# Adaptively modulated state-space mixer with a sixteen-expert routed feed-forward layer

A Trainium2 kernel in raw Bass, and a series of changes to it. Each change is traced through the code, then its result is given.

The kernel runs a state-space mixing stage on 384 tokens and then a routed feed-forward layer over `NE` = 16 experts, with each engine's program written out and ordered by named semaphores. For each expert, Pool loads 96 slot entries into `gidx` and gathers rows of `h2_d` into `xg`; PE transposes them through `ps[5]` and `ps[6]`, and DVE copies them into `xgT`. PE multiplies by the gate and up weights that SP streams into `ring`, ACT and DVE form the gated product, and PE transposes it and multiplies by the down weights into `ps[3]` and `ps[4]`. ACT and DVE evict the result into `yrow` and count the evictions in `y_ev`, after which Pool scatters `yrow` into `y2_d` and counts the send in `y_sent`. If some expert has more than `CAP` tokens, further rounds run; at the end PE spreads the final gains into PSUM, and DVE combines, normalises and hands the rows to SP for storing.

## The inputs

The reference program's inputs, by name, type and shape:

~~~text
x_prompt: float32 [1, 128, 1024]
x_sample: float32 [1, 256, 1024]
c: float32 [1, 1024]
state_ssm_re: float32 [1, 1, 2, 64, 64]
state_ssm_im: float32 [1, 1, 2, 64, 64]
c_ctx: float32 [1024]
norm_mix: float32 [1, 1024]
norm_ffn: float32 [1, 1024]
w_ada: float32 [1, 1024, 6144]
b_ada: float32 [1, 6144]
ssm_w_in: float32 [1, 1024, 1024]
ssm_lam_re: float32 [1, 2, 64, 64]
ssm_lam_im: float32 [1, 2, 64, 64]
ssm_log_dt: float32 [1, 2, 64]
ssm_b_re: float32 [1, 2, 64, 64, 16]
ssm_b_im: float32 [1, 2, 64, 64, 16]
ssm_c_re: float32 [1, 2, 64, 16, 64]
ssm_c_im: float32 [1, 2, 64, 16, 64]
ssm_d: float32 [1, 1024]
ssm_w_glu: float32 [1, 1024, 2048]
fnet_w_out: float32 [0, 1024, 1024]
router_w: float32 [1024, 16]
router_b: float32 [16]
moe_w_gate: float32 [1, 16, 1024, 1024]
moe_w_up: float32 [1, 16, 1024, 1024]
moe_w_down: float32 [1, 16, 1024, 1024]
norm_final: float32 [1024]
~~~

## The kernel

This version passes the check below. Parts that the changes do not touch are left out, as marked.

~~~python
from contextlib import ExitStack
import math
import concourse.bass as bass
from concourse import mybir
F32 = mybir.dt.float32
I32 = mybir.dt.int32
U32 = mybir.dt.uint32
ALU = mybir.AluOpType
ACT = mybir.ActivationFunctionType
AX = mybir.AxisListType
P = 128
D = 1024
KT = D // P
T_CTX, T_LAT = 128, 256
T = T_CTX + T_LAT
NT = T // P
G, GS, NS = 64, 16, 64
GP = G // 2
DG = 2 * GP
L = 4
CC, CL = T_CTX // L, T_LAT // L
C = CC + CL
CX = C + 1
SLOTS = CX + 1
NP_V = L + 1
NE, NGRP, EPG = 16, 4, 4
FE = 1024
CAP = 96
TT = CAP // 32
ROUNDS = T // CAP
EPS = 1e-6
OOB = 1 << 20
UNIT = 2048
NU = 12
MAGIC = 12582912.0
# ... lines 36 to 41 left out
PI_SAFE = 3.1415925
EXP_C = [1.0 / 5040, 1.0 / 720, 1.0 / 120, 1.0 / 24, 1.0 / 6, 0.5, 1.0]
def build(nc, x_prompt, x_sample, c, state_re, state_im, c_ctx, norm_mix, norm_ffn, w_ada, b_ada,
          w_in, lam_re, lam_im, log_dt, b_re, b_im, c_re, c_im, ssm_d, w_glu, router_w, router_b,
          w_gate, w_up, w_down, norm_final, y_prompt, y_sample, new_re, new_im):
    h2_d = nc.dram_tensor("h2_scratch", [T, D], F32, kind="Internal").ap()
    y2_d = nc.dram_tensor("y2_scratch", [2 * T, D], F32, kind="Internal").ap()
    list_d = nc.dram_tensor("slot_list", [NE * T, 2], I32, kind="Internal").ap()
    ctx = ExitStack()
    with ctx:
        def sb(name, shape, dt=F32):
            return ctx.enter_context(nc.sbuf_tensor(name, shape, dt))
        def sem(name):
            return ctx.enter_context(nc.semaphore(name))
        ring = sb("ring", [P, NU, UNIT])
        sreg = sb("sreg", [P, 2 * SLOTS * DG])
        vreg = sb("vreg", [P, 2 * DG * NP_V * GS])
        tmat = sb("tmat", [P, GP, L * GS])
        ada = sb("ada", [P, 3, 512])
        gains = sb("gains", [P, 512])
        ident = sb("ident", [P, P])
        bsel = sb("bsel", [P, 2, P])
        a4r = sb("a4r", [P, DG])
        a4i = sb("a4i", [P, 2, DG])
        h0 = sb("h0", [P, P])
        silu_c = sb("silu_c", [P, KT, 32])
        stat = sb("stat", [P, 16])
        scan_t = sb("scan_t", [P, 2, 2, P])
        cmb = sb("cmb", [P, 2, NT])
        dtab = sb("dtab", [P, 2, 8])
        i16 = sb("i16", [P, GS])
        sloti = sb("sloti", [P, 2, NT], U32)
        cmax = sb("cmax", [P, 1])
        cmaxi = sb("cmaxi", [P, 1], I32)
        gidx = sb("gidx", [P, 2], U32)
        sidx = sb("sidx", [P, 2], U32)
        pool_tick = sb("pool_tick", [1, 2])
        tab = tmat[:, :, :].rearrange("p g n -> p (g n)").rearrange("p (n g) -> p n g", g=DG)
        dskip = scan_t[:, :, :, :].rearrange("p a b n -> p (a b n)")[:, 0:256].rearrange(
            "p (a q h) -> p a q h", a=2, q=8)
        fins = scan_t[:, :, :, :].rearrange("p a b n -> p (a b n)")[0:2 * GP, 0:2 * P].rearrange(
            "p (d n) -> p d n", d=2)
        ada_w = ring[:, 0:2, :]
        uT = ring[:, 0:2, :].rearrange("p a b -> p (a b)")[:, 0:GP * CX].rearrange("p (g c) -> p g c", c=CX)
        w_pow = ring[:, 2:4, :].rearrange("p a (g k h) -> p a g k h", k=L, h=GS)
        u_c = ring[:, 2:4, :].rearrange("p a b -> p (a b)").rearrange("p (g i h) -> p g i h", i=L, h=GS)
# ... lines 88 to 90 left out
        S = sreg[:, :].rearrange("p (d c r g) -> p d c r g", d=2, c=SLOTS, r=2)
        off = [0]
        def cut(region, n):
            a = region[:, off[0]:off[0] + n]
            off[0] += n
            return a
# ... lines 97 to 112 left out
        V = vreg[:, :].rearrange("p (g r k h) -> p g r k h", r=2, k=NP_V, h=GS)
# ... lines 114 to 141 left out
        y2c = ring[:, 4:7, :].rearrange("p a b -> p (a b)").rearrange("p (k t n) -> p k t n", k=2, t=NT)
        m_out = h2
        ps = [ctx.enter_context(nc.psum_tensor(f"ps{i}", [P, 512], F32)) for i in range(8)]
        ld_cond, ld_x, ld_lam, ld_bc, ld_rows, ld_dtab = (sem(n) for n in (
            "ld_cond", "ld_x", "ld_lam", "ld_bc", "ld_rows", "ld_dtab"))
        ld_ada = [sem(f"ld_ada{i}") for i in range(2)]
        ld_win, ld_tmat, ld_glu, ld_xagain, ld_route, ld_y2 = (sem(n) for n in (
            "ld_win", "ld_tmat", "ld_glu", "ld_xagain", "ld_route", "ld_y2"))
        ld_unit = [sem(f"ld_unit{u}") for u in range(NU)]
        pool_zero, pool_const, pool_late = (sem(n) for n in ("pool_zero", "pool_const", "pool_late"))
        pe_tr, pe_ada, pe_bc, pe_w, pe_mod, pe_hT, pe_u, pe_uT, pe_k, pe_p, pe_y, pe_fin, pe_yT = (
            sem(n) for n in ("pe_tr", "pe_ada", "pe_bc", "pe_w", "pe_mod", "pe_hT", "pe_u", "pe_uT",
                             "pe_k", "pe_p", "pe_y", "pe_fin", "pe_yT"))
        pe_glu, pe_g1, pe_mod2, pe_h2T, pe_logit, pe_pos, pe_g2 = (sem(n) for n in (
            "pe_glu", "pe_g1", "pe_mod2", "pe_h2T", "pe_logit", "pe_pos", "pe_g2"))
        act_silu, act_sq, act_rt, act_trig, act_bc, act_pt, act_hT, act_u, act_uT, act_p, act_gelu = (
            sem(n) for n in ("act_silu", "act_sq", "act_rt", "act_trig", "act_bc", "act_pt", "act_hT",
                             "act_u", "act_uT", "act_p", "act_gelu"))
        act_yT, act_sig, act_h2T, act_score, act_fin, act_h0 = (sem(n) for n in (
            "act_yT", "act_sig", "act_h2T", "act_score", "act_fin", "act_h0"))
        dve_done = sem("dve_done")
        dve_dt, dve_trig, dve_bbar, dve_cs, dve_w, dve_v, dve_ms, dve_ada, dve_h, dve_k, dve_uT, dve_p = (
            sem(n) for n in ("dve_dt", "dve_trig", "dve_bbar", "dve_cs", "dve_w", "dve_v", "dve_ms",
                             "dve_ada", "dve_h", "dve_k", "dve_uT", "dve_p"))
        dve_h0, dve_scan, dve_x1, dve_h2, dve_mask, dve_slot, dve_cmax, dve_x2, dve_out = (sem(n) for n in (
            "dve_h0", "dve_scan", "dve_x1", "dve_h2", "dve_mask", "dve_slot", "dve_cmax", "dve_x2", "dve_out"))
        st_list, st_h2, st_out, st_scatter = (sem(n) for n in ("st_list", "st_h2", "st_out", "st_scatter"))
        unit_free, ld_idx, ld_xg, xt_ps, xt_ev, silu_done, prod_done, at_ps, at_ev, y_ev, ld_sidx, y_sent = (
            sem(n) for n in ("unit_free", "ld_idx", "ld_xg", "xt_ps", "xt_ev", "silu_done", "prod_done",
                             "at_ps", "at_ev", "y_ev", "ld_sidx", "y_sent"))
        ticks = [sem("gather_tick"), sem("send_tick")]
        flat_s = sreg[:, :]
        FS = 2 * SLOTS * DG
        def chunk_states(d0, slot0, dslot, swap):
            first = slot0 * DG + (GP if swap else 0)
            return bass.AP(flat_s.tensor, flat_s.offset + first,
                           [[FS, P], [(SLOTS + dslot) * DG, 2], [-GP if swap else GP, 2], [1, GP]])
        def lam_rows(a):
            return a.rearrange("a d (g i) s -> (a d g) (i s)", i=2)
        block = ctx.enter_context(nc.Block())
        @block.sync
        def _(sp):
            def ada_piece(n):
                b, k = divmod(n, KT)
                if n >= 2:
                    sp.wait_ge(pe_ada, n - 1)
                sp.dma_start(ada_w[:, n % 2, :],
                             w_ada[0, k * P:(k + 1) * P, b * UNIT:(b + 1) * UNIT]).then_inc(ld_ada[n % 2], 16)
            for t in range(NT):
                src = x_prompt[0] if t == 0 else x_sample[0, (t - 1) * P:t * P, :]
                sp.dma_start(x_sb[:, t, :], src).then_inc(ld_x, 16)
            for n in range(KT):
                ada_piece(n)
# ... lines 195 to 218 left out
            for t in range(NT):
                src = x_prompt[0] if t == 0 else x_sample[0, (t - 1) * P:t * P, :]
                sp.dma_start(x1[:, t, :], src).then_inc(ld_xagain, 16)
            sp.dma_start(rw, router_w.rearrange("(k p) e -> p k e", p=P)).then_inc(ld_route, 16)
            sp.dma_start(rb, router_b.rearrange("(a e) -> a e", a=1).broadcast_to((P, NE))).then_inc(ld_route, 16)
            sp.dma_start(gfin, norm_final.rearrange("(a e) -> a e", a=1).broadcast_to((P, D))).then_inc(ld_route, 16)
            def load_unit(u, e):
                if u < KT:
                    for h, w in enumerate((w_gate, w_up)):
                        sp.dma_start(ring[:, u, h * D:(h + 1) * D],
                                     w[0, bass.ds(e, 1), u * P:(u + 1) * P, :].rearrange("a p n -> (a p) n")
                                     ).then_inc(ld_unit[u], 16)
                else:
                    for h in range(2):
                        k = 2 * (u - KT) + h
                        sp.dma_start(ring[:, u, h * D:(h + 1) * D],
                                     w_down[0, bass.ds(e, 1), k * P:(k + 1) * P, :].rearrange("a p n -> (a p) n")
                                     ).then_inc(ld_unit[u], 16)
            sp.wait_ge(pe_glu, 12)
            for u in range(NU):
                load_unit(u, 0)
            with sp.Fori(1, NE) as e:
                for u in range(NU):
                    sp.wait_ge(unit_free, e * NU + (u + 1 - NU))
                    load_unit(u, e)
            sp.wait_ge(y_sent, 16 * NE)
            v = sp.value_load(cmaxi[0:1, 0:1], min_val=0, max_val=T)
            with sp.If(v > CAP):
                with sp.Fori(1, ROUNDS) as r:
                    with sp.Fori(0, NE) as e:
                        for u in range(NU):
                            sp.wait_ge(unit_free, r * (NE * NU) + e * NU + (u + 1 - NU))
                            load_unit(u, e)
                sp.wait_ge(y_sent, 16 * NE * ROUNDS)
            sp.nop()
            for k in range(2):
                sp.dma_start(y2c[:, k, :, :], y2_d[k * T:(k + 1) * T, :].rearrange("(t p) n -> p t n", p=P)
                             ).then_inc(ld_y2, 16)
            for t in range(NT):
                sp.wait_ge(dve_out, t + 1)
                dst = y_prompt[0] if t == 0 else y_sample[0, (t - 1) * P:t * P, :]
                sp.dma_start(dst, yo[:, t, :]).then_inc(st_out, 16)
            sp.wait_ge(st_out, 16 * (4 + NT))
            sp.wait_ge(st_h2, 16 * NT)
            sp.wait_ge(st_list, 16)
            sp.wait_ge(st_scatter, 16 * 2 * NT)
        @block.gpsimd
        def _(pool):
            n = [0]
            def after(ins):
                n[0] += 1
                ins.then_inc(pool_const, 1)
                pool.wait_ge(pool_const, n[0])
# ... lines 272 to 288 left out
            def late(ins):
                n[0] += 1
                ins.then_inc(pool_late, 1)
                pool.wait_ge(pool_late, n[0])
# ... lines 293 to 312 left out
            pool.wait_ge(dve_slot, 1)
            for k in range(2):
                for t in range(NT):
                    pool.indirect_dma_start(out=list_d, out_offset=bass.IndirectOffsetOnAxis(
                        ap=sloti[:, k, t:t + 1], axis=0), in_=tokv[:, k, t, :], in_offset=None,
                        bounds_check=NE * T - 1, oob_is_err=False).then_inc(st_scatter, 16)
            pool.wait_ge(st_scatter, 16 * 2 * NT)
            pool.wait_ge(st_h2, 16 * NT)
            pool.wait_ge(dve_cmax, 1)
            last_token = pool.to_reg(T - 1)
            last_row = pool.to_reg(2 * T - 1)
            def carry_waits(which, before):
                pool.wait_ge(ticks[which], before)
                pool.tensor_tensor(pool_tick[:, which:which + 1], ident[0:1, 0:1], ident[0:1, 0:1], ALU.mult
                                   ).then_inc(ticks[which], 1)
            def gather(base, nth, used):
                pool.wait_ge(ld_xg, nth * 16)
                pool.dma_start(gidx[0:CAP, :], list_d[bass.ds(base, CAP), :].bitcast(U32)).then_inc(ld_idx, 16)
                pool.wait_ge(ld_idx, nth * 16 + 16)
                if used is not None:
                    pool.wait_ge(xt_ps, used)
                carry_waits(0, nth)
                pool.indirect_dma_start(out=xg[0:CAP, :], out_offset=None, in_=h2_d,
                                        in_offset=bass.IndirectOffsetOnAxis(ap=gidx[0:CAP, 0:1], axis=0),
                                        bounds_check=last_token, oob_is_err=False).then_inc(ld_xg, 16)
            def send(base, it):
                pool.dma_start(sidx[0:CAP, :], list_d[bass.ds(base, CAP), :].bitcast(U32)).then_inc(ld_sidx, 16)
                pool.wait_ge(ld_sidx, it * 16 + 16)
                pool.wait_ge(y_ev, it * 12 + 12)
                carry_waits(1, it)
                pool.indirect_dma_start(out=y2_d, out_offset=bass.IndirectOffsetOnAxis(
                    ap=sidx[0:CAP, 1:2], axis=0), in_=yrow[0:CAP, :], in_offset=None,
                    bounds_check=last_row, oob_is_err=False).then_inc(y_sent, 16)
                pool.wait_ge(y_sent, it * 16 + 16)
            gather(0, 0, None)
            with pool.Fori(0, NE - 1) as e:
                gather(e * T + T, e + 1, e + 1)
                send(e * T, e)
            send((NE - 1) * T, NE - 1)
            v = pool.value_load(cmaxi[0:1, 0:1], min_val=0, max_val=T)
            with pool.If(v > CAP):
                with pool.Fori(1, ROUNDS) as r:
                    gather(r * CAP, r * NE, r * NE)
                    with pool.Fori(0, NE - 1) as e:
# ... lines 357 to 361 left out
        def _(act):
# ... lines 363 to 391 left out
            act.wait_ge(pe_tr, 2)
            act.activation(h0[:], ps[4][:, 0:P], ACT.Copy).then_inc(act_h0, 1)
            braw = t2[:, 0:2 * DG * GS].rearrange("p (r g h) -> p r g h", r=2, h=GS)
            for m in range(4):
# ... lines 396 to 402 left out
            for m in range(4):
# ... lines 404 to 406 left out
                act.activation(cs3[:, 1, :, 4 * m:4 * m + 4], src[:, 1], ACT.Copy, scale=-1.0)
                act.activation(cs3[:, 2, :, 4 * m:4 * m + 4], src[:, 0], ACT.Copy, scale=-1.0).then_inc(act_bc, 1)
            act.wait_ge(ld_x, 16 * NT)
            for t in range(NT):
# ... lines 411 to 424 left out
            for m in range(2 * NT):
                t, k0 = m // 2, 4 * (m % 2)
                act.wait_ge(pe_hT, m + 1)
                act.activation(hT[:, k0:k0 + 4, t * P:(t + 1) * P],
                               ps[4 + m % 2][:, :].rearrange("p (k n) -> p k n", k=4), ACT.Copy).then_inc(act_hT, 1)
            for m in range(8):
                i, half = m // 2, m % 2
# ... lines 432 to 435 left out
            for m in range(0, 8, 2):
                act.wait_ge(pe_uT, m + 1)
                src = ps[4 + m % 4][:, 0:4 * C].rearrange("p (g c) -> p g c", c=C)
                act.activation(uT[:, 4 * m:4 * m + 4, 0:CC], src[:, :, 0:CC], ACT.Copy)
                act.activation(uT[:, 4 * m:4 * m + 4, CC + 1:CX], src[:, :, CC:C], ACT.Copy).then_inc(act_uT, 1)
            for m in range(32):
                d, g0 = m // 16, 2 * (m % 16)
# ... lines 443 to 446 left out
                act.activation(S[0:64, d, 1 - d:1 - d + CX, :, g0:g0 + 2].rearrange("p c r g -> p g r c"),
                               ps[2 * (m % 4)][0:64, 0:4 * CX].rearrange("p (g r c) -> p g r c", g=2, r=2),
                               ACT.Copy).then_inc(act_p, 1)
            for d in range(2):
                act.wait_ge(pe_fin, d + 1)
                act.activation(fins[:, d, :], ps[6 + d][0:2 * GP, 0:P], ACT.Copy).then_inc(act_fin, 1)
            for m in range(8):
                gb, i = m // 2, m % 2
# ... lines 455 to 458 left out
            for k in range(KT):
                act.wait_ge(pe_yT, k + 1)
                src = ps[4 + k % 4][:, 0:L * CX].rearrange("p (i c) -> p c i", i=L)
                dst = yT[:, k, :].rearrange("p (c i) -> p c i", i=L)
                act.activation(dst[:, 0:CC, :], src[:, 0:CC, :], ACT.Copy)
                act.activation(dst[:, CC:C, :], src[:, CC + 1:CX, :], ACT.Copy).then_inc(act_yT, 1)
            for m in range(6):
                act.wait_ge(pe_glu, 2 * m + 2)
# ... lines 467 to 472 left out
                    act.wait_ge(act_sq, NT + t)
                act.activation(yrow, x1[:, t, :], ACT.Square, accum_out=stat[:, t:t + 1]).then_inc(act_sq, 1)
            act.wait_ge(dve_ms, 2)
            act.activation(stat[:, 4:4 + NT], stat[:, 4:4 + NT], ACT.Sqrt).then_inc(act_rt, 1)
            for m in range(2 * NT):
                t, k0 = m // 2, 4 * (m % 2)
                act.wait_ge(pe_h2T, m + 1)
                act.activation(h2T[:, k0:k0 + 4, t * P:(t + 1) * P],
                               ps[4 + m % 2][:, :].rearrange("p (k n) -> p k n", k=4), ACT.Copy).then_inc(act_h2T, 1)
                if m % 2:
                    act.wait_ge(dve_h2, t + 1)
                    act.dma_start(h2_d[t * P:(t + 1) * P, :], h2[:, t, :]).then_inc(st_h2, 16)
            act.wait_ge(pe_logit, NT)
            act.activation(route[:, 0], ps[6][:, 0:NT * NE].rearrange("p (t e) -> p t e", t=NT), ACT.Sigmoid
                           ).then_inc(act_score, 1)
            def expert(it):
                for t in range(TT):
                    act.wait_ge(unit_free, it * NU + KT)
                    act.activation(sg[:, t, :], ps[t][:, 0:256], ACT.Silu).then_inc(silu_done, 1)
                act.wait_ge(at_ps, it * TT + 2)
                act.activation(aT[:, 0:2, :, :], ps[7][:, :].rearrange("p (t c n) -> p t c n", t=2, c=2), ACT.Copy
                               ).then_inc(at_ev, 1)
                act.wait_ge(at_ps, it * TT + 3)
                act.activation(aT[:, 2, :, :], ps[4][:, 256:512].rearrange("p (c n) -> p c n", c=2), ACT.Copy
                               ).then_inc(at_ev, 1)
                act.wait_ge(unit_free, it * NU + NU)
                act.wait_ge(y_sent, it * 16)
                for t in range(TT):
                    for j in range(2):
                        src = ps[3 + t // 2][32 * j:32 * j + 32, 256 * (t % 2):256 * (t % 2) + 256]
                        act.activation(yrow[32 * t:32 * t + 32, 256 * j:256 * j + 256], src, ACT.Copy
                                       ).then_inc(y_ev, 1)
            act.wait_ge(dve_cmax, 1)
            with act.Fori(0, NE) as e:
                expert(e)
            v = act.value_load(cmaxi[0:1, 0:1], min_val=0, max_val=T)
# ... lines 509 to 513 left out
            for t in range(NT):
                act.wait_ge(dve_x2, t + 1)
                act.activation(h2[:, t, :], x1[:, t, :], ACT.Square, accum_out=stat[:, t:t + 1]).then_inc(act_sq, 1)
                act.wait_ge(dve_ms, 3 + t)
                act.activation(stat[:, 4 + t:5 + t], stat[:, 4 + t:5 + t], ACT.Sqrt).then_inc(act_rt, 1)
        @block.tensor
        def _(pe):
            def ada_piece(n):
                b, k = divmod(n, KT)
                pe.wait_ge(ld_ada[n % 2], 16 * (n // 2 + 1))
                for j in range(4):
                    last = pe.matmul(ps[b][32 * j:32 * j + 32, :], silu_c[:, k, :],
                                     ada_w[:, n % 2, j * 512:(j + 1) * 512], start=(k == 0), stop=(k == KT - 1))
                last.then_inc(pe_ada, 1)
            def spread(bank, b, j, cond):
                return pe.matmul(bank[:, :], bsel[32 * j:32 * j + 32, cond, :], ada[32 * j:32 * j + 32, b, :],
                                 start=True, stop=True)
            pe.wait_ge(pool_const, 11)
            pe.wait_ge(ld_cond, 32)
            pe.transpose(ps[3][:, 0:16], rows[0:16, :], ident[0:16, 0:16]).then_inc(pe_tr, 1)
            pe.wait_ge(ld_lam, 16 * 5)
            pe.wait_ge(dve_dt, 1)
            pe.transpose(ps[4][:, 0:P], hnat, ident[:])
            pe.transpose(ps[7][:, 0:P], lnat, ident[:])
            pe.transpose(ps[7][:, P:P + DG], dtexp[0:DG, :], ident[0:DG, 0:DG]).then_inc(pe_tr, 1)
            pe.wait_ge(ld_bc, 16 * 6)
            for m in range(8):
# ... lines 541 to 595 left out
            for m in range(8):
                if m >= 4:
                    pe.wait_ge(act_uT if m % 2 == 0 else dve_uT, (m - 4) // 2 + (1 if m % 2 == 0 else 2))
                for g in range(4 * m, 4 * m + 4):
                    src = u_c[0:C, 2 * g:2 * g + 2, :, :].rearrange("p i j h -> p (i j h)")
# ... lines 601 to 669 left out
            for m in range(6):
                t, half = m // 2, m % 2
                if m in (0, 2):
                    if m:
                        pe.wait_ge(dve_x1, 2)
                    spread(ps[6], 1, 0, m // 2)
                    spread(ps[7], 1, 1, m // 2).then_inc(pe_g1, 1)
                if m >= 2:
                    pe.wait_ge(dve_x1, m - 1)
# ... lines 679 to 685 left out
            for cond in range(2):
                if cond:
                    pe.wait_ge(dve_h2, 1)
                for b in range(2):
                    spread(ps[b], 2, b, cond)
                    last = spread(ps[2 + b], 1, 2 + b, cond)
                last.then_inc(pe_mod2, 1)
            for m in range(2 * NT):
                t, k0 = m // 2, 4 * (m % 2)
                pe.wait_ge(dve_h2, t + 1)
                if m >= 2:
                    pe.wait_ge(act_h2T, m - 1)
                for k in range(k0, k0 + 4):
                    last = pe.transpose(ps[4 + m % 2][:, (k % 4) * P:(k % 4 + 1) * P],
                                        h2[:, t, k * P:(k + 1) * P], ident[:])
                last.then_inc(pe_h2T, 1)
            pe.wait_ge(act_h2T, 6)
            pe.wait_ge(ld_route, 48)
            for t in range(NT):
# ... lines 705 to 710 left out
            for t in range(NT + 1):
                out = ps[7][:, t * NE:(t + 1) * NE]
                for u in range(min(t + 1, NT)):
                    last = pe.matmul(out, tri[:, 0 if u == t else 1, :], route[:, 20, u, :],
                                     start=(u == 0), stop=(u == min(t, NT - 1)))
            last.then_inc(pe_pos, 1)
            def transpose_x(nth):
                pe.wait_ge(ld_xg, nth * 16 + 16)
                for k in range(KT):
                    bank, col = (ps[5], k) if k < 5 else (ps[6], k - 5)
                    last = pe.transpose(bank[:, col * CAP:(col + 1) * CAP], xg[0:CAP, k * P:(k + 1) * P],
                                        ident[0:CAP, 0:CAP])
                last.then_inc(xt_ps, 1)
            def expert(it, last_of_round):
                pe.wait_ge(xt_ev, it * 2 + 2)
                pe.wait_ge(prod_done, it * TT)
                for k in range(KT):
                    pe.wait_ge(ld_unit[k], it * 32 + 32)
                    w = ring[:, k, :].rearrange("p (a n) -> p a n", a=2)
                    for t in range(TT):
                        for j in range(4):
                            last = pe.matmul(ps[t][32 * j:32 * j + 32, :], xgT[:, k, 32 * t:32 * t + 32],
                                             w[:, :, 256 * j:256 * j + 256], start=(k == 0), stop=(k == KT - 1))
                    last.then_inc(unit_free, 1)
                if not last_of_round:
                    transpose_x(it + 1)
                for t in range(TT):
                    pe.wait_ge(prod_done, it * TT + (t + 1))
                    if t == 2:
                        pe.wait_ge(y_ev, it * 12)
                    for c2 in range(2):
                        out = ps[7][:, 256 * t + P * c2:256 * t + P * c2 + P] if t < 2 else \
                            ps[4][:, 256 + P * c2:256 + P * c2 + P]
                        last = pe.transpose(out, act_a[:, t, c2 * P:(c2 + 1) * P], ident[:])
                    last.then_inc(at_ps, 1)
                pe.wait_ge(at_ev, it * 2 + 2)
                pe.wait_ge(y_ev, it * 12)
                for kk in range(KT):
                    j, c2 = kk // 2, kk % 2
                    if c2 == 0:
                        pe.wait_ge(ld_unit[KT + j], it * 32 + 32)
                    for t in range(TT):
                        for dj in range(4):
                            last = pe.matmul(ps[3 + t // 2][32 * dj:32 * dj + 32, 256 * (t % 2):256 * (t % 2) + 256],
                                             aT[:, t, c2, 32 * j:32 * j + 32],
                                             ring[:, KT + j, c2 * D + 256 * dj:c2 * D + 256 * dj + 256],
                                             start=(kk == 0 and t != 1), stop=(kk == KT - 1),
                                             skip_group_check=True)
                    if c2 == 1:
                        last.then_inc(unit_free, 1)
# ... lines 761 to 766 left out
            with pe.If(v > CAP):
                with pe.Fori(1, ROUNDS) as r:
                    transpose_x(r * NE)
                    with pe.Fori(0, NE - 1) as e:
                        expert(r * NE + e, False)
                    expert(r * NE + NE - 1, True)
            pe.nop()
            for cond in range(2):
                for b in range(2):
                    last = spread(ps[(5, 0)[cond] + b], 2, 2 + b, cond)
            last.then_inc(pe_g2, 1)
        @block.vector
        def _(dve):
            n = [0]
            def step(ins, wait=True):
                n[0] += 1
                ins.then_inc(dve_done, 1)
                if wait:
                    dve.wait_ge(dve_done, n[0])
# ... lines 786 to 789 left out
            X, N_, R_, Q_ = (tab[:, i, :] for i in (0, 1, 2, 3))
            LR, LI, DT, MAG = (tab[:, i, :] for i in (9, 10, 11, 12))
# ... lines 792 to 796 left out
            def exp_of(out):
                step(ts(N_, X, LOG2E, MAGIC, ALU.mult, ALU.add))
                step(ts(N_, N_, -MAGIC, None, ALU.add))
                step(ts(N_, N_, -126.0, 127.0, ALU.max, ALU.min))
                step(stt(R_, N_, -LN2_HI, X, ALU.mult, ALU.add))
                step(stt(R_, N_, -LN2_LO, R_, ALU.mult, ALU.add))
                step(ts(R_, R_, -88.0, 1.0, ALU.max, ALU.min))
                step(ts(Q_, R_, EXP_C[0], None, ALU.mult))
                for coef in EXP_C[1:]:
                    step(stt(Q_, Q_, coef, R_, ALU.add, ALU.mult))
# ... lines 807 to 811 left out
            TH = tab[:, 13, :]
# ... lines 813 to 825 left out
            WR = tab[:, 14:18, :].rearrange("p n g -> p (n g)").rearrange("p (g k) -> p g k", k=L)
            WI = tab[:, 18:22, :].rearrange("p n g -> p (n g)").rearrange("p (g k) -> p g k", k=L)
            VR = tab[:, 22:27, :].rearrange("p n g -> p (n g)").rearrange("p (g k) -> p g k", k=NP_V)
            VI = tab[:, 27:32, :].rearrange("p n g -> p (n g)").rearrange("p (g k) -> p g k", k=NP_V)
            AR, AI = tab[:, 4, :], tab[:, 5, :]
# ... lines 831 to 833 left out
            PR, PI_ = tab[:, 7, :], tab[:, 8, :]
# ... lines 835 to 854 left out
            NR, DEN, FR, FI = tab[:, 6, :], tab[:, 13, :], tab[:, 7, :], tab[:, 8, :]
# ... lines 856 to 870 left out
            def over_h(a):
                return a.rearrange("p (g a) -> p g a", a=1).to_broadcast((P, DG, GS))
# ... lines 873 to 881 left out
            def outer(out, tmp, pr, pi, three, r, g, nk):
                def powers(a):
                    return a[:, g, :].rearrange("p g (k a) -> p g k a", a=1).to_broadcast((P, GP, nk, GS))
                def rep(a):
                    return a[:, g, :].rearrange("p g (a h) -> p g a h", a=1).to_broadcast((P, GP, nk, GS))
                step(tt(out, powers(pr), rep(three[0]), ALU.mult), False)
                step(tt(tmp, powers(pi), rep(three[1]), ALU.mult))
                return tt(out, out, tmp, ALU.add)
# ... lines 890 to 900 left out
            def v_part(d, r):
                g = slice(d * GP, (d + 1) * GP)
                outer(V[:, g, r], tmp_v, VR, VI, (cs3[:, r], cs3[:, 1 + r]), r, g, NP_V).then_inc(dve_v, 1)
                dve.wait_ge(dve_v, 2 * d + r + 1)
# ... lines 905 to 907 left out
            def ada_rows(b):
                dve.wait_ge(pe_ada, KT * (b + 1))
                step(tt(ada[:, b, :], ps[b][:, :], ada[:, b, :], ALU.add))
                if b == 0:
                    stt(ada[64:P, 0, :], ada[64:P, 0, :], 1.0, gains[64:P, :], ALU.add, ALU.mult).then_inc(dve_ada, 1)
                elif b == 2:
                    stt(ada[0:64, 2, :], ada[0:64, 2, :], 1.0, gains[0:64, :], ALU.add, ALU.mult).then_inc(dve_ada, 1)
                else:
                    dve.sem_inc(dve_ada, 1)
# ... lines 917 to 919 left out
            step(dve.reciprocal(stat[:, 4:4 + NT], stat[:, 4:4 + NT]))
            def modulate(t, src, dst, mod, done):
                dve.wait_ge(mod, 1 if t == 0 else 2)
                for b in range(2):
                    c2 = slice(512 * b, 512 * b + 512)
                    step(stt(dst[:, t, c2], src[:, t, c2], stat[:, 4 + t:5 + t], ps[b][:, :], ALU.mult, ALU.mult),
                         b == 1)
                step(tt(dst[:, t, 0:512], dst[:, t, 0:512], ps[2][:, :], ALU.add))
                tt(dst[:, t, 512:D], dst[:, t, 512:D], ps[3][:, :], ALU.add).then_inc(done, 1)
# ... lines 929 to 945 left out
            for m in range(1, 8, 2):
                dve.wait_ge(pe_uT, m + 1)
                src = ps[4 + m % 4][:, 0:4 * C].rearrange("p (g c) -> p g c", c=C)
                step(cp(uT[:, 4 * m:4 * m + 4, 0:CC], src[:, :, 0:CC]), False)
                cp(uT[:, 4 * m:4 * m + 4, CC + 1:CX], src[:, :, CC:C]).then_inc(dve_uT, 2 if m == 1 else 1)
            for m in range(4):
                i, mq = m // 2, m % 2
# ... lines 953 to 973 left out
            for k in range(CL - 1):
# ... lines 975 to 985 left out
                for x in range(2):
                    for st in live:
                        tb = scan_t[:, st, x, :].rearrange("p (d r g) -> p d r g", d=2, r=2)
                        to = chunk_states(0, f[st] + 1, b[st] - 1 - f[st] - 1, False)
                        dve.wait_ge(dve_done, mark[st] - (1 - x) if x == 0 else max(prev[st], mark[st]))
                        step(tt(to, to, tb, ALU.add), False)
                        prev[st] = n[0]
# ... lines 993 to 995 left out
            for m in range(6):
                t, half = m // 2, m % 2
                c2 = slice(512 * half, 512 * half + 512)
                dve.wait_ge(act_sig, m + 1)
                dve.wait_ge(pe_g1, 1 if t == 0 else 2)
                step(tt(prod, sig, ps[2 * (m % 2)][:, :], ALU.mult))
                step(tt(prod, prod, ps[6 + half][:, :], ALU.mult))
# ... lines 1003 to 1013 left out
            def over_e(a):
                return a.to_broadcast((P, NT, NE))
# ... lines 1016 to 1024 left out
            def per_group(a, i):
                return a.rearrange("p t (g m) -> p t g m", g=NGRP)[:, :, :, i]
# ... lines 1027 to 1030 left out
            def first_max(val, m1, key, rk, shape, out):
                step(dve.tensor_reduce(m1, val, AX.X, ALU.max))
                step(tt(key, val, m1.to_broadcast(shape), ALU.is_equal))
                step(tt(key, key, rk, ALU.mult))
                step(dve.tensor_reduce(m1, key, AX.X, ALU.max))
                step(tt(out, key, m1.to_broadcast(shape), ALU.is_equal))
# ... lines 1037 to 1067 left out
            ins.then_inc(dve_slot, 1)
            def evict_x(nth):
                dve.wait_ge(xt_ps, nth + 1)
                cp(xgT[:, 0:5, :], ps[5][:, 0:5 * CAP].rearrange("p (k n) -> p k n", k=5)).then_inc(xt_ev, 1)
                cp(xgT[:, 5:8, :], ps[6][:, 0:3 * CAP].rearrange("p (k n) -> p k n", k=3)).then_inc(xt_ev, 1)
            def expert(it, last_of_round):
                for t in range(TT):
                    dve.wait_ge(silu_done, it * TT + (t + 1))
                    tt(act_a[:, t, :], sg[:, t, :], ps[t][:, 256:512], ALU.mult).then_inc(prod_done, 1)
                if not last_of_round:
                    evict_x(it + 1)
                dve.wait_ge(unit_free, it * NU + NU)
                dve.wait_ge(y_sent, it * 16)
                for t in range(TT):
                    for j in range(2, 4):
                        src = ps[3 + t // 2][32 * j:32 * j + 32, 256 * (t % 2):256 * (t % 2) + 256]
                        cp(yrow[32 * t:32 * t + 32, 256 * j:256 * j + 256], src).then_inc(y_ev, 1)
            evict_x(0)
            with dve.Fori(0, NE - 1) as e:
                expert(e, False)
            expert(NE - 1, True)
            v = dve.value_load(cmaxi[0:1, 0:1], min_val=0, max_val=T)
            with dve.If(v > CAP):
                with dve.Fori(1, ROUNDS) as r:
                    evict_x(r * NE)
                    with dve.Fori(0, NE - 1) as e:
                        expert(r * NE + e, False)
                    expert(r * NE + NE - 1, True)
            dve.nop()
            dve.wait_ge(ld_y2, 32)
            dve.wait_ge(pe_g2, 1)
            for t in range(NT):
                g = 5 if t == 0 else 0
                step(ts(m_out[:, t, :], y2c[:, 0, t, :], cmb[:, 0, t:t + 1], None, ALU.mult))
                step(stt(m_out[:, t, :], y2c[:, 1, t, :], cmb[:, 1, t:t + 1], m_out[:, t, :], ALU.mult, ALU.add))
                for b in range(2):
                    c2 = slice(512 * b, 512 * b + 512)
                    step(tt(m_out[:, t, c2], m_out[:, t, c2], ps[g + b][:, :], ALU.mult), b == 1)
                tt(x1[:, t, :], x1[:, t, :], m_out[:, t, :], ALU.add).then_inc(dve_x2, 1)
                dve.wait_ge(act_sq, 2 * NT + t + 1)
                ts(stat[:, 4 + t:5 + t], stat[:, t:t + 1], 1.0 / D, EPS, ALU.mult, ALU.add).then_inc(dve_ms, 1)
                dve.wait_ge(act_rt, 3 + t)
                step(dve.reciprocal(stat[:, 4 + t:5 + t], stat[:, 4 + t:5 + t]))
                stt(yo[:, t, :], x1[:, t, :], stat[:, 4 + t:5 + t], gfin, ALU.mult, ALU.mult).then_inc(dve_out, 1)
_INS = ["x_prompt", "x_sample", "c", "state_ssm_re", "state_ssm_im", "c_ctx", "norm_mix", "norm_ffn",
# ... lines 1113 to 1115 left out
_OUTS = [("y_prompt", (1, T_CTX, D)), ("y_sample", (1, T_LAT, D)),
         ("new_re", (1, 1, 2, G, NS)), ("new_im", (1, 1, 2, G, NS))]
def kernel(**inputs):
# ... lines 1119 to 1123 left out
    for name in _INS:
        a = np.ascontiguousarray(inputs[name])
        arrays[f"in_{name}"] = a
        args.append(nc.dram_tensor(f"in_{name}", a.shape, mybir.dt.from_np(a.dtype), kind="ExternalInput").ap())
    for name, shape in _OUTS:
        args.append(nc.dram_tensor(f"out_{name}", shape, F32, kind="ExternalOutput").ap())
# ... lines 1130 to 1133 left out
~~~

## The check

Each version is built for the chip and then run in the instruction-level simulator with its race detector on. The run must end, and the outputs must be finite and agree with the reference within bounds. A version can fail by a data race (a PSUM bank conflict among them), a semaphore race, a deadlock, NaN or inf, wrong values, a read of memory that it has not written, or a refusal by the build. The simulator fills memory that was never written with NaN and refuses most reads of bytes that still belong to an earlier tile.

## Change 1, to the kernel above

This one passes the check and is taken as given; some later changes start from it.

~~~diff
--- before.py
+++ after.py
@@ -169,7 +169,8 @@
         unit_free, ld_idx, ld_xg, xt_ps, xt_ev, silu_done, prod_done, at_ps, at_ev, y_ev, ld_sidx, y_sent = (
             sem(n) for n in ("unit_free", "ld_idx", "ld_xg", "xt_ps", "xt_ev", "silu_done", "prod_done",
                              "at_ps", "at_ev", "y_ev", "ld_sidx", "y_sent"))
-        ticks = [sem("gather_tick"), sem("send_tick")]
+        y_free = sem("y_free")
+        ticks = [sem("gather_tick"), sem("send_tick"), y_free]
         flat_s = sreg[:, :]
         FS = 2 * SLOTS * DG
         def chunk_states(d0, slot0, dslot, swap):
~~~

## Change 2, to the kernel above

~~~diff
--- before.py
+++ after.py
@@ -75,7 +75,6 @@
         cmaxi = sb("cmaxi", [P, 1], I32)
         gidx = sb("gidx", [P, 2], U32)
         sidx = sb("sidx", [P, 2], U32)
-        pool_tick = sb("pool_tick", [1, 2])
         tab = tmat[:, :, :].rearrange("p g n -> p (g n)").rearrange("p (n g) -> p n g", g=DG)
         dskip = scan_t[:, :, :, :].rearrange("p a b n -> p (a b n)")[:, 0:256].rearrange(
             "p (a q h) -> p a q h", a=2, q=8)
@@ -169,7 +168,6 @@
         unit_free, ld_idx, ld_xg, xt_ps, xt_ev, silu_done, prod_done, at_ps, at_ev, y_ev, ld_sidx, y_sent = (
             sem(n) for n in ("unit_free", "ld_idx", "ld_xg", "xt_ps", "xt_ev", "silu_done", "prod_done",
                              "at_ps", "at_ev", "y_ev", "ld_sidx", "y_sent"))
-        ticks = [sem("gather_tick"), sem("send_tick")]
         flat_s = sreg[:, :]
         FS = 2 * SLOTS * DG
         def chunk_states(d0, slot0, dslot, swap):
@@ -321,17 +319,12 @@
             pool.wait_ge(dve_cmax, 1)
             last_token = pool.to_reg(T - 1)
             last_row = pool.to_reg(2 * T - 1)
-            def carry_waits(which, before):
-                pool.wait_ge(ticks[which], before)
-                pool.tensor_tensor(pool_tick[:, which:which + 1], ident[0:1, 0:1], ident[0:1, 0:1], ALU.mult
-                                   ).then_inc(ticks[which], 1)
             def gather(base, nth, used):
                 pool.wait_ge(ld_xg, nth * 16)
                 pool.dma_start(gidx[0:CAP, :], list_d[bass.ds(base, CAP), :].bitcast(U32)).then_inc(ld_idx, 16)
                 pool.wait_ge(ld_idx, nth * 16 + 16)
                 if used is not None:
                     pool.wait_ge(xt_ps, used)
-                carry_waits(0, nth)
                 pool.indirect_dma_start(out=xg[0:CAP, :], out_offset=None, in_=h2_d,
                                         in_offset=bass.IndirectOffsetOnAxis(ap=gidx[0:CAP, 0:1], axis=0),
                                         bounds_check=last_token, oob_is_err=False).then_inc(ld_xg, 16)
@@ -339,7 +332,6 @@
                 pool.dma_start(sidx[0:CAP, :], list_d[bass.ds(base, CAP), :].bitcast(U32)).then_inc(ld_sidx, 16)
                 pool.wait_ge(ld_sidx, it * 16 + 16)
                 pool.wait_ge(y_ev, it * 12 + 12)
-                carry_waits(1, it)
                 pool.indirect_dma_start(out=y2_d, out_offset=bass.IndirectOffsetOnAxis(
                     ap=sidx[0:CAP, 1:2], axis=0), in_=yrow[0:CAP, :], in_offset=None,
                     bounds_check=last_row, oob_is_err=False).then_inc(y_sent, 16)
~~~

The change removes `pool_tick`, the `ticks` semaphores and `carry_waits`, so the indirect DMAs in `gather` and `send` directly follow their waits. Two things are to be checked: whether the gather into `xg` is still ordered after the `ld_idx` and `xt_ps` waits, and whether the scatter from `yrow` is still ordered after the `ld_sidx` and `y_ev` waits.

Pass `nth` of `gather` first waits for `ld_xg` at `nth * 16`, so the previous gather has landed before `gidx` is reloaded. The load adds 16, and `pool.wait_ge(ld_idx, nth * 16 + 16)` asks for the full count. `xt_ps` is raised by the last of the eight transposes that read `xg`, and matmuls complete in program order, so `xt_ps` at `nth` means that `xg` has been read `nth` times. The Trainium skill's DMA page places a wait on the issuing sequencer, before dispatch; the gather is the next Pool instruction and starts behind both waits.

In `send`, `ld_sidx` must reach `it * 16 + 16` and `y_ev` must reach `it * 12 + 12`. ACT evicts j = 0, 1 and DVE j = 2, 3 over three tiles, which gives 6 + 6 = 12. Both engines hold expert `it` behind `wait_ge(y_sent, it * 16)`, so no eviction of expert `it + 1` can fill the count early. The scatter follows these waits with all twelve blocks of `yrow` in place, and the closing wait on `y_sent` protects `sidx`.

Verdict: it passes the check.

Result: the version passed the check.

## Change 3, on top of change 1

~~~diff
--- before.py
+++ after.py
@@ -339,7 +339,7 @@
             def send(base, it):
                 pool.dma_start(sidx[0:CAP, :], list_d[bass.ds(base, CAP), :].bitcast(U32)).then_inc(ld_sidx, 16)
                 pool.wait_ge(ld_sidx, it * 16 + 16)
-                pool.wait_ge(y_ev, it * 12 + 12)
+                pool.wait_ge(y_ev, it * 12 + 24)
                 carry_waits(1, it)
                 pool.indirect_dma_start(out=y2_d, out_offset=bass.IndirectOffsetOnAxis(
                     ap=sidx[0:CAP, 1:2], axis=0), in_=yrow[0:CAP, :], in_offset=None,
~~~

The change raises the `y_ev` count that `send` waits for from `it * 12 + 12` to `it * 12 + 24`. Two things are to be checked: whether `y_ev` can reach `it * 12 + 24` before `y_sent` counts send `it`, and whether `yrow` holds exactly the rows of expert `it` when the indirect DMA of `send` reads it.

Each expert adds 12 to `y_ev`: six evictions on ACT and six on DVE. For `it` = 0 the new wait asks for 24, so it needs the evictions of experts 0 and 1. Pool's order is `gather(0, 0, None)`, then in pass `e` = 0 `gather` with `nth` = 1 and `send(0, 0)`. The gather with `nth` = 2 belongs to pass `e` = 1, behind this send.

Expert 0 completes and `y_ev` stands at 12. In expert 1, PE finishes the gate and up matmuls and calls `transpose_x(2)`, which waits for `ld_xg` at 48 and finds 32. `at_ps` stays at 3, and ACT waits for 5 before its evictions. DVE enters `evict_x(2)` and waits for `xt_ps` at 3, holding 2. So `y_ev` stays at 12, Pool stays in `send(0, 0)`, and the third gather is never issued.

As to `yrow`, ACT and DVE also guard expert 1's writes with `y_sent` at 16, a count that only the blocked send gives. `yrow` keeps expert 0's rows and the scatter never reads them.

Verdict: it deadlocks.

Result: the version deadlocked.

~~~text
DeadlockException: Deadlock detected!
simulate(): machine quiescent with 24 timeline(s) still parked — deadlock:
  core 0 I-1052: parked on SemWait { wait: SyncWait { sync_type: semaphore, id: 199, ant_name: Some("at_ps"), wait_mode: sem_ge_reg, wait_value: None, wait_reg: Some("Activation_tmp_1049") }, receive_overhead_ns: 8 }
  core 0 I-1054: parked on DeviceAcquire { device: Engine { engine: Activation, component: WAIT_STAGE }, role: OTHER, parts: DeviceParts { mask: 65535, mode: 0 } }
  core 0 I-272: parked on SemWait { wait: SyncWait { sync_type: semaphore, id: 192, ant_name: Some("unit_free"), wait_mode: sem_ge_reg, wait_value: None, wait_reg: Some("SP_tmp_269") }, receive_overhead_ns: 0 }
[cut]
~~~

## Change 4, on top of change 1

~~~diff
--- before.py
+++ after.py
@@ -75,7 +75,7 @@
         cmaxi = sb("cmaxi", [P, 1], I32)
         gidx = sb("gidx", [P, 2], U32)
         sidx = sb("sidx", [P, 2], U32)
-        pool_tick = sb("pool_tick", [1, 2])
+        pool_tick = sb("pool_tick", [1, 3])
         tab = tmat[:, :, :].rearrange("p g n -> p (g n)").rearrange("p (n g) -> p n g", g=DG)
         dskip = scan_t[:, :, :, :].rearrange("p a b n -> p (a b n)")[:, 0:256].rearrange(
             "p (a q h) -> p a q h", a=2, q=8)
@@ -323,11 +323,12 @@
             last_token = pool.to_reg(T - 1)
             last_row = pool.to_reg(2 * T - 1)
             def carry_waits(which, before):
-                pool.wait_ge(ticks[which], before)
+                pool.wait_ge(ticks[which], before + 1)
                 pool.tensor_tensor(pool_tick[:, which:which + 1], ident[0:1, 0:1], ident[0:1, 0:1], ALU.mult
                                    ).then_inc(ticks[which], 1)
             def gather(base, nth, used):
-                pool.wait_ge(ld_xg, nth * 16)
+                if used is not None:
+                    pool.wait_ge(ld_xg, nth * 16)
                 pool.dma_start(gidx[0:CAP, :], list_d[bass.ds(base, CAP), :].bitcast(U32)).then_inc(ld_idx, 16)
                 pool.wait_ge(ld_idx, nth * 16 + 16)
                 if used is not None:
@@ -339,7 +340,7 @@
             def send(base, it):
                 pool.dma_start(sidx[0:CAP, :], list_d[bass.ds(base, CAP), :].bitcast(U32)).then_inc(ld_sidx, 16)
                 pool.wait_ge(ld_sidx, it * 16 + 16)
-                pool.wait_ge(y_ev, it * 12 + 12)
+                pool.wait_ge(y_ev, it * 12 + 24)
                 carry_waits(1, it)
                 pool.indirect_dma_start(out=y2_d, out_offset=bass.IndirectOffsetOnAxis(
                     ap=sidx[0:CAP, 1:2], axis=0), in_=yrow[0:CAP, :], in_offset=None,
@@ -497,7 +498,7 @@
                 act.activation(aT[:, 2, :, :], ps[4][:, 256:512].rearrange("p (c n) -> p c n", c=2), ACT.Copy
                                ).then_inc(at_ev, 1)
                 act.wait_ge(unit_free, it * NU + NU)
-                act.wait_ge(y_sent, it * 16)
+                act.wait_ge(y_free, it + 1)
                 for t in range(TT):
                     for j in range(2):
                         src = ps[3 + t // 2][32 * j:32 * j + 32, 256 * (t % 2):256 * (t % 2) + 256]
@@ -724,7 +725,7 @@
                 last.then_inc(xt_ps, 1)
             def expert(it, last_of_round):
                 pe.wait_ge(xt_ev, it * 2 + 2)
-                pe.wait_ge(prod_done, it * TT)
+                pe.wait_ge(prod_done, it * TT + TT)
                 for k in range(KT):
                     pe.wait_ge(ld_unit[k], it * 32 + 32)
                     w = ring[:, k, :].rearrange("p (a n) -> p a n", a=2)
@@ -736,16 +737,16 @@
                 if not last_of_round:
                     transpose_x(it + 1)
                 for t in range(TT):
-                    pe.wait_ge(prod_done, it * TT + (t + 1))
+                    pe.wait_ge(prod_done, it * TT + (TT + t + 1))
                     if t == 2:
-                        pe.wait_ge(y_ev, it * 12)
+                        pe.wait_ge(y_ev, it * 12 + 12)
                     for c2 in range(2):
                         out = ps[7][:, 256 * t + P * c2:256 * t + P * c2 + P] if t < 2 else \
                             ps[4][:, 256 + P * c2:256 + P * c2 + P]
                         last = pe.transpose(out, act_a[:, t, c2 * P:(c2 + 1) * P], ident[:])
                     last.then_inc(at_ps, 1)
                 pe.wait_ge(at_ev, it * 2 + 2)
-                pe.wait_ge(y_ev, it * 12)
+                pe.wait_ge(y_ev, it * 12 + 12)
                 for kk in range(KT):
                     j, c2 = kk // 2, kk % 2
                     if c2 == 0:
@@ -1078,11 +1079,13 @@
                 if not last_of_round:
                     evict_x(it + 1)
                 dve.wait_ge(unit_free, it * NU + NU)
-                dve.wait_ge(y_sent, it * 16)
+                dve.wait_ge(y_free, it + 1)
                 for t in range(TT):
                     for j in range(2, 4):
                         src = ps[3 + t // 2][32 * j:32 * j + 32, 256 * (t % 2):256 * (t % 2) + 256]
                         cp(yrow[32 * t:32 * t + 32, 256 * j:256 * j + 256], src).then_inc(y_ev, 1)
+            dve.sem_inc(prod_done, TT)
+            dve.sem_inc(y_ev, 12)
             evict_x(0)
             with dve.Fori(0, NE - 1) as e:
                 expert(e, False)
~~~

The change offsets the waits on `ticks`, `prod_done` and `y_ev` by one iteration, seeds the latter two on DVE, and makes the `yrow` evictions wait on `y_free`. Two things are to be checked: whether `ticks[0]` and `ticks[1]` reach `before + 1` ahead of each `carry_waits` increment, and whether `y_free` reaches `it + 1` once `yrow` is free for expert `it`.

`carry_waits` executes `pool.wait_ge(ticks[which], before + 1)` and only afterwards the `pool.tensor_tensor` that carries `.then_inc(ticks[which], 1)`, both on the Pool queue. `gather(0, 0, None)` calls `carry_waits(0, 0)`, which asks `ticks[0]` for 1 while the count is 0. The diff seeds `prod_done` with 3 and `y_ev` with 12 on DVE, and gives `ticks` no seed. The increment stands behind the wait that needs it, so Pool halts in the first gather, after its index load.

The indirect DMA into `xg` is not issued and `ld_xg` stays 0. PE's `transpose_x` with `nth` = 0 waits for 16, DVE's `evict_x(0)` waits for `xt_ps` at 1, and PE's expert 0 lacks the 2 counts of `xt_ev`. `unit_free` stays 0, and ACT waits for 8.

`y_free` is `ticks[2]`. `gather` passes index 0 and `send` passes index 1, so the third column goes unused and expert 0's wait for `y_free` at 1 is a second fault. It stands behind expert 0's matmuls, which never begin.

Verdict: it deadlocks.

Result: the version deadlocked.

~~~text
DeadlockException: Deadlock detected!
simulate(): machine quiescent with 27 timeline(s) still parked — deadlock:
  core 0 I-1049: parked on SemWait { wait: SyncWait { sync_type: semaphore, id: 192, ant_name: Some("unit_free"), wait_mode: sem_ge_reg, wait_value: None, wait_reg: Some("Activation_tmp_1046") }, receive_overhead_ns: 8 }
  core 0 I-1051: parked on DeviceAcquire { device: Engine { engine: Activation, component: WAIT_STAGE }, role: OTHER, parts: DeviceParts { mask: 65535, mode: 0 } }
  core 0 I-1053: parked on DeviceAcquire { device: Engine { engine: Activation, component: WAIT_STAGE }, role: OTHER, parts: DeviceParts { mask: 65535, mode: 0 } }
  core 0 I-2891: parked on DeviceAcquire { device: Engine { engine: PE, component: WAIT_STAGE }, role: OTHER, parts: DeviceParts { mask: 65535, mode: 0 } }
[cut]
~~~

## Change 5, on top of change 2

~~~diff
--- before.py
+++ after.py
@@ -168,6 +168,7 @@
         unit_free, ld_idx, ld_xg, xt_ps, xt_ev, silu_done, prod_done, at_ps, at_ev, y_ev, ld_sidx, y_sent = (
             sem(n) for n in ("unit_free", "ld_idx", "ld_xg", "xt_ps", "xt_ev", "silu_done", "prod_done",
                              "at_ps", "at_ev", "y_ev", "ld_sidx", "y_sent"))
+        ticks = [sem("gather_tick"), sem("send_tick")]
         flat_s = sreg[:, :]
         FS = 2 * SLOTS * DG
         def chunk_states(d0, slot0, dslot, swap):
@@ -1089,7 +1090,7 @@
             dve.wait_ge(ld_y2, 32)
             dve.wait_ge(pe_g2, 1)
             for t in range(NT):
-                g = 5 if t == 0 else 0
+                g = 0 if t == 0 else 2
                 step(ts(m_out[:, t, :], y2c[:, 0, t, :], cmb[:, 0, t:t + 1], None, ALU.mult))
                 step(stt(m_out[:, t, :], y2c[:, 1, t, :], cmb[:, 1, t:t + 1], m_out[:, t, :], ALU.mult, ALU.add))
                 for b in range(2):
~~~

The change allocates the two `ticks` semaphores again and makes the final DVE loop read its gains from `ps[0]` and `ps[1]` or `ps[2]` and `ps[3]`. Two things are to be checked: whether the banks `ps[g + b]` hold the gains that `spread` wrote for that `t` before `pe_g2`, and whether the `ticks` semaphores can stand allocated without `carry_waits`.

PE's last loop calls `spread(ps[(5, 0)[cond] + b], 2, 2 + b, cond)`. For `cond` = 0 it writes `ps[5]` and `ps[6]`, for `cond` = 1 `ps[0]` and `ps[1]`. `pe_g2` sits on the fourth matmul, and the Trainium skill's TensorE page states that matmuls complete in program order, so DVE's wait covers all four. Condition 0 belongs to tile 0, as `dve.wait_ge(mod, 1 if t == 0 else 2)` in `modulate` shows.

The new `g` makes t = 0 read `ps[0]` and `ps[1]`, the gains of condition 1. For t = 1 and 2 it reads `ps[2]` and `ps[3]`, which `spread` does not write here: `ps[2]` holds the last expert's gate and up products for tile 2, and `ps[3]` its down products for tiles 0 and 1. These values are finite and already complete, so no wait is broken. They multiply `m_out`, which goes through `x1` into `yo`, so `y_prompt` and `y_sample` both take in a feed-forward term scaled by the wrong numbers.

The two `ticks` semaphores raise the printed list from 104 to 106, against the 256 on the core, of which some are reserved, and the diff adds no wait on them.

Verdict: it gives wrong values.

Result: the version gave wrong values.

~~~text
output 0 (1, 128, 1024): relative error 1.137e+00 (under 2e-2 is asked for); farthest at (0, 103, 668): -24.08963394165039 for 53.644901275634766
output 1 (1, 256, 1024): relative error 1.402e+00 (under 2e-2 is asked for); farthest at (0, 22, 545): -80.50847625732422 for 51.42869567871094
output 2 (1, 1, 2, 64, 64): relative error 1.971e-06 (under 2e-2 is asked for); farthest at (0, 0, 1, 51, 10): 0.19158963859081268 for 0.19159062206745148
output 3 (1, 1, 2, 64, 64): relative error 1.991e-06 (under 2e-2 is asked for); farthest at (0, 0, 1, 2, 0): 0.42636963725090027 for 0.4263710379600525
~~~
